# A change to a kernel

A Trainium2 kernel in raw Bass. Each change is traced through the code before it is run; then its result is given, and at the end why.

## The inputs

From the reference program:

~~~python
D_MODEL = 1024
BATCH = 1
SEQ = 256
DEPTH = 1
MIX_WIDTH = D_MODEL
HEAD_DIM = 64
SWA_Q_HEADS = 8
SWA_KV_HEADS = 2
SWA_GROUP = SWA_Q_HEADS // SWA_KV_HEADS
WINDOW = 128
BLOCK = 128
DIFF_HEADS = 4
DIFF_VDIM = 2 * HEAD_DIM
Q_BLOCK = 128
SWA_Q_COLS = SWA_Q_HEADS * HEAD_DIM
SWA_KV_COLS = SWA_KV_HEADS * HEAD_DIM
DIFF_QK_COLS = DIFF_HEADS * 2 * HEAD_DIM
DIFF_V_COLS = DIFF_HEADS * DIFF_VDIM
IN_COLS = SWA_Q_COLS + 2 * SWA_KV_COLS + 2 * DIFF_QK_COLS + DIFF_V_COLS
SWA_OUT = SWA_Q_HEADS * HEAD_DIM
DIFF_OUT = DIFF_HEADS * DIFF_VDIM
MEM_LEN = 256
CROSS_HEADS = 4
CROSS_HEAD_DIM = D_MODEL // CROSS_HEADS
D_FF = 4 * D_MODEL
ROPE_THETA = 10000.0
NORM_EPS = 1e-5
DEPTH_2 = 2
D_FF_2 = 2816
N_EVEN = (DEPTH_2 + 1) // 2
N_ODD = DEPTH_2 // 2
N_ADA = 9
EPS = 1e-6
NEG_INF = -1e30
CONV_WIDTH = 512
CONV_GROUPS = 8
CONV_TAPS = 3
MLA_HEADS = 8
MLA_NOPE = 64
MLA_ROPE = 32
MLA_V = 64
Q_LORA = 256
KV_LORA = 128
HY_IN = 3 * CONV_WIDTH + Q_LORA + KV_LORA + MLA_ROPE
def setup_inputs(seed=0):
    out = dict(first_inputs(seed))
    for name, value in second_inputs(seed + 1).items():
        if name != "x":
            out[name + "_2"] = value
    return out
def setup_inputs(seed=0):
    import zlib
    import numpy as np
    out = dict(_drawn_inputs(seed))
    spreads = {}
    factors = {'g_mix': 3.006,
     'sinks': 7.919,
     'lambda_q1': 3.711,
     'lambda_k2': 8.0,
     'g_diff': 4.324,
     'g_cross': 8.0,
     'g_mem': 8.0,
     'g_mlp': 3.185,
     'g_final': 2.747,
     'norm_g_2': 5.022,
     'final_g_2': 8.43,
     'hy_q_norm_2': 60.353,
     'hy_kv_norm_2': 64.0,
     'nsa_cmp_pe_2': 57.976,
     'nsa_gate_b_2': 64.0,
     'nsa_cmp_w1_2': 3.115}
    for name, (base, spread) in spreads.items():
        noise = np.random.default_rng([zlib.crc32(name.encode()), seed]).standard_normal(out[name].shape)
        drawn = base * np.exp(spread * noise) if base else spread * noise
        out[name] = __import__('jax').numpy.asarray(drawn.astype(out[name].dtype))
    for name, factor in factors.items():
        out[name] = (out[name] * factor).astype(out[name].dtype)
    return out
~~~

## The kernel

This version passes the check below. Parts that the changes do not touch are left out, as marked.

~~~python
import itertools
import math
from contextlib import ExitStack
import numpy as np
import concourse.bass as bass
from concourse import mybir
F32 = mybir.dt.float32
F32R = mybir.dt.float32r
I32 = mybir.dt.int32
ALU = mybir.AluOpType
ACT = mybir.ActivationFunctionType
AX = mybir.AxisListType
P = 128
S = 256
NT = S // P
D = 1024
KC = D // P
# ... lines 18 to 38 left out
NC = (S - 32) // 16 + 1
# ... lines 40 to 42 left out
class Turns:
    def __init__(self):
        self.who = []
    def add(self, who):
# ... lines 47 to 56 left out
class Plan:
# ... lines 58 to 85 left out
        self.ada_open = []
        self.ada_t = None
        self.ada_done = {}
        self.ada_closed = 0
# ... lines 90 to 100 left out
        self.slots.append(dict(n=WIDE if self.wide else RING, zc=self.zc_left))
# ... lines 102 to 106 left out
        last, zc = [None] * WIDE, None
# ... lines 108 to 143 left out
        for c0, w_, to in blocks:
# ... lines 145 to 180 left out
        last = self.groups[-1]["g"]
        return dict(w=wv, gate=gate, k0=k0, banks=[2 * ((last + 1 + nb) % 2) for nb in range(2)],
                    taken=[last - 1 + nb for nb in range(2)])
# ... lines 184 to 205 left out
        return dict(acc0=acc0, low=low, host=host, banks=[[o["banks"][nb] + tt for nb in range(2)] for tt in range(NT)], gate=o["gate"])
# ... lines 207 to 252 left out
        return dict(kind="edge_post", edge=st, splits=self.tick(b - 2, b + 1))
    def norm_stats(self, src, width, scale, shift=None, chunk0=0, eps=1e-6, to="a"):
# ... lines 255 to 261 left out
        st.update(squares=dict(self.n_squares), rstd=[self.n_rstd - 1, self.n_rstd])
        self.stage("norm_stats", **st)
        return st
    def norm_rows(self, st):
        for who in "AD":
            self.n_xn[who] += 1
        st["xn"] = dict(self.n_xn)
        self.stage("norm_rows", **st)
    def norm_turn(self, st, col0=0, width=None, **to):
        st = dict(st, col0=col0, width=width or st["width"], lo0=self.norm_rounds, hi0=self.n_hi, **to)
# ... lines 272 to 281 left out
    def gate(self, layer, m):
        self.n_gates += 1
        self.ada_needed(layer, m)
        last = max(self.ada_done[layer, 2 * m + i] for i in range(2))
        self.stage("gate", last=last, t=self.T.add("A"), need=self.x_ready, n=self.n_gates, layer=layer, m=m)
# ... lines 287 to 300 left out
    def ada_needed(self, layer, part):
        assert self.ada_closed >= layer * ADA_N + 2 * (part + 1)
    def ada_until(self, units):
        self.ada_room = units
    def ada_unit(self):
        out = []
        for m in list(self.ada_open):
            m["age"] += 1
            out += self.ada_step(m)
        latest = self.ada_open[-1] if self.ada_open else None
        if self.ada_todo and self.ada_room >= 6 and (latest is None or latest["age"] >= self.ada_every[self.ada_n % 2]):
            out += self.ada_start()
        self.ada_room -= 1
        return out
    def ada_step(self, m):
# ... lines 316 to 333 stand in the diff
            m = self.ada_open[0]
            m["age"] += 1
            out += self.ada_step(m)
        return out
    def ada_start(self):
        layer, b = self.ada_todo.pop(0)
        m = dict(layer=layer, b=b, n=self.ada_n, age=0, scores=len(self.groups), norms=self.norm_seen)
        self.ada_n += 1
        self.ada_open.append(m)
        return [("ada_in", dict(m, h=0))]
    def mlp(self, kind, w_up, w_down, n, hb, gate, name):
# ... lines 345 to 357 left out
        def up(i, fills, tts, **kw):
# ... lines 359 to 361 left out
            return ("up", dict(dict(k0=k0, nk=ups[i], u=us[i], fills=fills, tts=tts, cs=range(ups[i]),
# ... lines 363 to 368 left out
        def hid_turn(tt, fills, base):
            t = self.T.add("AD")
            return t, ("hidT", dict(tt=tt, t=t, fill=fills[tt], base=base))
        double = kind == "swiglu"
        for j in range(n):
            e, us = [], {}
            fills = [self.U.add("D"), self.U.add("D")]
            base = 2 * (j % 2) if double else 0
# ... lines 377 to 418 left out
        return dict(acc0=acc0, low=low, host=host, banks=[[2 * tt + nb for nb in range(2)] for tt in range(NT)],
                    gate=gate and (self.n_gates, gate[2]))
    def mlp_tail(self, j, down_unit, downs, t_last, fills, last_base, base, hid_turn):
        e, low, host = [], dict(splits=None, skip=0), {}
        def down(u, i, t, base, tts, free, final=False, nbs=(0, 1), **kw):
# ... lines 424 to 485 left out
    def attend(which, turned, w, gate, nest, k0=0, late=None):
# ... lines 487 to 530 left out
    for layer in range(2):
# ... lines 532 to 629 left out
def attention_groups(p, which):
# ... lines 631 to 640 left out
    else:
        for br in (0, 1):
            spec += [dict(kind="nsa", br=br, t=t, h0=h, nh=4) for t in range(NT) for h in (0, 4, 8, 12)]
        spec += [dict(kind="cmp", t=t, h0=h, nh=8) for h in (0, 8) for t in range(NT)]
# ... lines 645 to 657 left out
def attention_turns(p, spec, nest):
    inner = {}
    for i in range(len(spec) + 3):
        if 1 <= i <= len(spec):
            g = spec[i - 1]
            n = (len(g["turn"]) + 3) // 4
            g["rounds"] = [p.T.add("A") for k in range(n)]
# ... lines 665 to 667 left out
        if 2 <= i < len(spec) + 2:
            spec[i - 2]["fill"] = p.U.add("D")
# ... lines 670 to 672 left out
def build(nc, A, out):
    p = make_plan(A)
    ctx = ExitStack()
    with ctx:
        def sb(name, shape, dt=F32):
            return ctx.enter_context(nc.sbuf_tensor(name, [P] + shape, dt))
        def sem(name):
            return ctx.enter_context(nc.semaphore(name))
# ... lines 681 to 686 left out
        aT = sb("aT", [KC, S], F32R)
        aTl = sb("aTl", [KC, S], F32R)
# ... lines 689 to 691 left out
        qT = sb("qT", [8, S])
        kz = sb("kz", [12, S])
        sp = sb("sp", [2, 1024])
        pT = sb("pT", [2, 8, P])
        tmp = sb("tmp", [2, 512])
        gbc = sb("gbc", [D])
        prow = sb("prow", [4, P])
# ... lines 699 to 705 stand in the diff
        causal_r = sb("causal_r", [P], F32R)
        band_r = sb("band_r", [S], F32R)
        cmask = sb("cmask", [NT, NC])
        cneg = sb("cneg", [NT, NC])
        prm = sb("prm", [N_PRM])
        prm2 = sb("prm2", [176])
        mod = sb("mod", [2, 72])
        msc = sb("msc", [3, 8])
        cact = sb("cact", [KC])
# ... lines 715 to 736 left out
        dsk = sb("dsk", [3, 2, 4])
        sums = sb("sums", [3, 8])
        rinv = sb("rinv", [3, 8])
        rg = sb("rg", [3, 8])
# ... lines 741 to 746 stand in the diff
        wide = sb("wide", [2, UNIT], F32R)
        vcb = kz[:, 10:12, :]
        gain = kz[:, 0:4, :].rearrange("p a b -> p (a b)")
        R, Rl = [[t[:, 2 * kv:2 * kv + 2, :].rearrange("p a (b c) -> p (a b) c", c=32) for kv in range(2)]
# ... lines 751 to 756 left out
        def tbank(n):
            return ps[:, 6 + n % 2, :]
        def sbank(g):
            return ps[:, 2 * (g % 2):2 * (g % 2) + 2, :].rearrange("p a b -> p (a b)")
        w_raw = [sem(f"w_raw{i}") for i in range(RING)]
# ... lines 762 to 768 stand in the diff
        mem_loaded, small_loaded = sem("mem_loaded"), sem("small_loaded")
        prm_loaded, gain_loaded = sem("prm_loaded"), sem("gain_loaded")
        consts_set = sem("consts_set")
        cact_ready, trig_ready, ang_ready = sem("cact_ready"), sem("trig_ready"), sem("ang_ready")
        lam_sums, lam_exps = sem("lam_sums"), sem("lam_exps")
        ss_act, ss_dve, rstd_ready = sem("ss_act"), sem("ss_dve"), sem("rstd_ready")
        root_ready, back_ready = sem("root_ready"), sem("back_root_ready")
        xn_act, xn_dve, xt_ready = sem("xn_act"), sem("xn_dve"), sem("turned_scaled")
        xg_ready, out_act, out_dve = sem("xg_ready"), sem("out_act"), sem("out_dve")
        nhi_ready, nlo_ready = sem("norm_hi_ready"), sem("norm_lo_ready")
        x_ready = sem("x_ready")
        z_roped, v_done, g_done = sem("z_roped"), sem("vector_steps"), sem("pool_steps")
        s_ready, s_taken, m_ready = sem("scores_ready"), sem("scores_taken"), sem("max_ready")
        p_ready, p_mixed, o_stored = sem("probs_ready"), sem("probs_mixed"), sem("o_stored")
        r_ready = sem("act_part_ready")
        dn_ss, dn_r, dn_done = sem("diff_ss"), sem("diff_rstd"), sem("diff_normed")
        gate_kept, gbc_loaded = sem("gate_kept"), sem("gbc_loaded")
        conv_y, conv_hi = sem("conv_y"), sem("conv_hi")
        conv_done, packed, kz_zero = sem("conv_done"), sem("packed"), sem("kz_zero")
        cmp_gathered, masks_set, gdiff_ready = sem("cmp_gathered"), sem("masks_set"), sem("gdiff_ready")
        cmp_r, cmp_rhi, cmp_rlo = sem("cmp_rows"), sem("cmp_rows_hi"), sem("cmp_rows_lo")
        gl_ready, gates_ready, stored = sem("gate_logits"), sem("gates_ready"), sem("stored")
        T, U = p.T, p.U
        first_stage = p.stages[0]
        def wait_used(eng, u, j):
            kind = p.used[u(j if isinstance(j, int) else 2)][0]
            eng.wait_ge({"w": w_used, "u": u_ready, "t": t_ready, "acc": acc_done}[kind], at(j, lambda j: p.used[u(j)][1]))
        def wait_emptied(eng, turns, n, j=0):
            n_ = n(j if isinstance(j, int) else 2)
            for who, s in (("A", t_act if turns is T else u_act), ("D", t_dve if turns is T else u_dve)):
# ... lines 799 to 806 left out
        def half(t, tt, h):
# ... lines 808 to 810 left out
        def square_dst(key, st, tt, h):
            return z[:, tt, D + 512 * h:D + 512 * h + 512] if key == "g" else half(xn, tt, h)
        def wait_half(eng, st, tt, h):
            if st["acc"] is None:
# ... lines 815 to 817 left out
        def edge_args(st, c):
            kind, i = st["scale"]
            scale = prm[:, i + c:i + c + 1] if kind == "prm" else msc[:, i, c:c + 1]
            if st["shift"] is None:
                return scale, None
            layer, part_ = st["shift"]
# ... lines 824 to 913 left out
        def o_columns(st, r):
            c0 = st["chunk0"]
            if st.get("tiles"):
                return (slice(None), slice(c0, c0 + 4), slice(r * P, (r + 1) * P)), P
            return (slice(None), slice(c0 + 2 * r, c0 + 2 * r + 2), slice(None)), S
# ... lines 919 to 929 left out
        def wait_hi(act, u):
            act.wait_ge(w_raw[u % RING], arrived[u])
            if p.slots[u]["last"] is not None:
                wait_used(act, lambda j: p.slots[u]["last"], 0)
            if p.slots[u]["zc"]:
                fill, conv = p.slots[u]["zc"]
                act.wait_ge(u_ready, fill + 1)
# ... lines 937 to 942 left out
        def split_hi_half(act, units, i, first=None):
            for u in units:
                n = words(u) // 2
                c = slice(n * i, n * i + n)
# ... lines 947 to 951 left out
                elif first is not None:
                    ins.then_inc(first, 1)
        def split_lo(dve, units):
            for u in units:
                dve.wait_ge(w_hi, u + 1)
# ... lines 957 to 963 stand in the diff
            for tt in range(NT):
                sy.dma_start(x[:, tt], A["x"][0, tt * P:(tt + 1) * P, :]).then_inc(x_loaded[tt], 16)
            for u, (src, a, b, _) in enumerate(p.units):
                slot = u % RING
# ... lines 968 to 979 left out
            for tt in range(NT):
                for h in range(2):
# ... lines 982 to 985 left out
                    sy.dma_start(out[0, tt * P:(tt + 1) * P, 512 * h:512 * h + 512], half(xn, tt, h)).then_inc(stored, 16)
            sy.wait_ge(stored, 16 * 2 * NT)
        @block.tensor
        def _(pe):
# ... lines 990 to 993 left out
            def turn(t, items, rows=P):
                wait_free(pe, T, lambda j: t)
                for k, (src, col, kp) in enumerate(items):
                    m = src.shape[-1]
                    last = pe.transpose(tbank(t)[0:m, col:col + kp], src, ident[0:kp, 0:kp])
                last.then_inc(t_ready, 1)
# ... lines 1000 to 1004 left out
            def params(st):
                pe.wait_ge(consts_set, 2)
                warm(20)
                pe.wait_ge(prm_loaded, 16 * N_PRM_DMA)
                pe.wait_ge(consts_set, N_CONST)
# ... lines 1010 to 1012 left out
            def norm_turn(st):
                n, nch, c0 = st["n"], st["width"] // P, st["col0"]
                dst = norm_dst(st)
                def some(r, tt):
                    for k in range(min(2, nch - 2 * r)):
                        last = pe.transpose(tbank(st["rounds"][r])[:, k * S + tt * P:k * S + (tt + 1) * P],
# ... lines 1019 to 1026 left out
                for r, t in enumerate(st["rounds"]):
# ... lines 1028 to 1030 left out
                    some(r, 1).then_inc(t_ready, 1)
# ... lines 1032 to 1058 left out
            def linear(st):
                c0 = st["chunk0"]
                a, h = (aT, aTl), (hT, hTl)
                lhs = {"a": [a] * KC, "h": [h] * 4, "ha": [h] * 4 + [a] * 4}[st["lhs"]]
                for b, (n0, w, parts, fills, to, post) in enumerate(st["blocks"]):
# ... lines 1064 to 1066 left out
                    for i, tt in order:
                        part = parts[i]
                        u, k0, per, end = part["u"], part["k0"], part["per"], part["end"]
                        cols = slice(part["off"], part["off"] + w)
# ... lines 1071 to 1076 left out
                        if to == "conv":
                            for c in range(2):
                                cols = slice((2 * tt + c) * P, (2 * tt + c + 1) * P)
# ... lines 1080 to 1102 left out
                        for what, m in part["ev"]:
                            if what == "ada_out":
                                ada_out(m)
                            elif what == "stage":
                                handle(m)
            def handle(st):
                if st["kind"] in table:
# ... lines 1110 to 1122 stand in the diff
                    for what, e, get in events(st, j):
                        if what == "hidT":
                            tt = e["tt"]
                            wait_emptied(pe, U, lambda j: e["fill"])
                            turn(e["t"], [(hid(tt)[:, c * P:(c + 1) * P], c * P, P) for c in range(hb // P)])
                        elif what == "hidP":
                            wait_emptied(pe, U, lambda j: e["fill"])
                            turn(e["t"], [(hid(tt)[:, (2 * e["pair"] + c) * P:(2 * e["pair"] + c + 1) * P], c * S + tt * P, P)
                                          for c in range(2) for tt in range(NT)])
                        elif what == "up":
                            use(lambda j: e["u"])
                            wv, wl = [t.rearrange("p (a b) -> p a b", b=512) for t in (hi_of(e["u"]), lo_of(e["u"]))]
                            for tt in e["tts"]:
                                if e["k0"] == 0:
                                    wait_free(pe, U, lambda j: e["fills"][tt])
                                for c in e["cs"]:
                                    kc = e["k0"] + c
                                    end = kc == KC - 1
                                    if j == 0:
                                        wait_left(st, kc, tt)
                                    last = three(ubank(e["fills"][tt]), aT[:, kc, tt * P:(tt + 1) * P],
                                                 aTl[:, kc, tt * P:(tt + 1) * P], wv[:, c], wl[:, c],
                                                 kc == 0, kc == KC - 1)
# ... lines 1146 to 1149 left out
                        elif what == "down":
# ... lines 1151 to 1157 left out
                            for c, tt, nb in order:
                                kc = e["base"] + e["k0"] + c
# ... lines 1160 to 1170 left out
                        elif what == "ada_out":
                            ada_out(e)
# ... lines 1173 to 1333 left out
            def cmp_hid(st):
                for kv, (u, t) in enumerate(zip(st["units"], st["rounds"])):
# ... lines 1336 to 1342 left out
                    last.then_inc(t_ready, 1)
# ... lines 1344 to 1347 left out
            def cmp_out(st):
                kv = st["kv"]
                for t in st["rounds"]:
# ... lines 1351 to 1358 left out
                    last.then_inc(t_ready, 1)
            def gate(st):
                pe.wait_ge(t_dve, T.emptied("D", st["last"]))
# ... lines 1362 to 1368 left out
        def _(act):
# ... lines 1370 to 1398 left out
            def edge_scale(st, tt):
# ... lines 1400 to 1402 left out
                act.activation(half(xn, tt, 1), src, ACT.Copy, scale=rstd[:, n, tt:tt + 1]).then_inc(xn_act, 1)
# ... lines 1404 to 1412 left out
            def edge_columns(st, tt):
# ... lines 1414 to 1416 left out
                def first_chunk():
                    act.wait_ge(t_ready, t1 + 1)
# ... lines 1419 to 1434 left out
            def edge(st):
# ... lines 1436 to 1448 left out
                if st["acc"] is None:
# ... lines 1450 to 1452 left out
                    act.wait_ge(t_dve, 1)
                    act.activation(cact[:, :], prm[:, C_COL:C_COL + KC], ACT.Silu).then_inc(cact_ready, 1)
# ... lines 1455 to 1473 left out
            def norm_stats(st):
                n, src, dst = st["n"], src_of(st), norm_dst(st)
                wait_src(act, st, 0)
                if st["turn"] > 2:
                    act.wait_ge(t_ready, st["turn"])
# ... lines 1479 to 1498 left out
            def ada_loaded_by(m):
                if any(w["n"] == m["n"] and w["h"] == m["q0"] // 4 for w in waiting):
                    ada_ask()
            def ada_load(m):
# ... lines 1503 to 1505 left out
                if m["n"] and m["h"]:
                    act.wait_ge(ada_sum, m["n"])
                elif m["n"]:
                    act.wait_ge(ada_mid, (KC - 1) * (m["n"] - 1) + 5)
# ... lines 1510 to 1547 left out
            def mlp(st):
                nk = st["hb"] // P
                def body(j):
                    for what, e, get in events(st, j):
# ... lines 1552 to 1554 left out
                        if what == "hidT":
                            act.wait_ge(t_ready, e["t"] + 1)
# ... lines 1557 to 1559 left out
                        elif what == "hidP":
                            act.wait_ge(t_ready, e["t"] + 1)
                            act.activation(hT[:, 2 * e["pair"]:2 * e["pair"] + 2, :].rearrange("p a b -> p (a b)"),
                                           tbank(e["t"]), ACT.Copy).then_inc(t_act, 1)
# ... lines 1564 to 1582 left out
            def turns_of(st):
                for t, dst in zip(st["rounds"], transposes(st)[1]):
                    if "A" in T.who[t]:
                        act.wait_ge(t_ready, t + 1)
# ... lines 1587 to 1589 left out
            def o_T(st):
                if st["ready"] == "diff":
                    act.wait_ge(gdiff_ready, 1)
                for r, t in enumerate(st["rounds"]):
                    to, b = o_columns(st, r)
                    act.wait_ge(t_ready, t + 1)
# ... lines 1596 to 1614 left out
            def probs_out(g):
                for r, t in enumerate(g["rounds"]):
                    m = len(g["turn"][4 * r:4 * r + 4])
                    act.wait_ge(t_ready, t + 1)
                    act.activation(pT[:, g["g"] % 2, 4 * r:4 * r + m, :].rearrange("p a b -> p (a b)"),
                                   tbank(t)[:, 0:m * P], ACT.Copy).then_inc(t_act, 1)
            def attend(st):
                gs = st["groups"]
                act.wait_ge(t_ready, st["turned"][-1] + 1)
# ... lines 1624 to 1627 left out
                for i in range(len(gs) + 3):
                    if st["ahead"] <= i < len(gs):
                        exps(gs[i])
                    if 1 <= i <= len(gs):
                        g = gs[i - 1]
                        if i >= 3:
                            act.wait_ge(u_ready, gs[i - 3]["fill"] + 1)
# ... lines 1635 to 1658 left out
            def cmp_hid(st):
                for kv, t in enumerate(st["rounds"]):
                    split_hi(act, st["splits"][kv])
                    act.wait_ge(t_ready, t + 1)
                    act.activation(hid_rows[0:32, kv, :], tbank(t)[0:32, 0:P], ACT.Silu).then_inc(t_act, 1)
            def cmp_turn(st):
                for kv, t in enumerate(st["rounds"]):
                    act.wait_ge(t_ready, t + 1)
                    act.activation(hidc[:, kv, :], tbank(t)[:, 0:32], ACT.Copy).then_inc(t_act, 1)
                act.activation(dsk[:, 0, 1, 0:1], dsk[:, 0, 0, 0:1], ACT.Exp)
            def gate(st):
                act.wait_ge(t_ready, st["t"] + 1)
                if st["n"] > 1:
                    act.wait_ge(gate_kept, 16 * (st["n"] - 1))
                act.activation(grow[0:8, :], tbank(st["t"])[0:8, 0:P], ACT.Copy).then_inc(t_act, 1)
# ... lines 1674 to 1681 left out
        def _(dve):
# ... lines 1683 to 1690 left out
            def params(st):
                r0, r1 = st["rounds"]
                dve.wait_ge(t_ready, r0 + 1)
                dve.tensor_copy(prm[:, :], tbank(r0)[:, 0:N_PRM]).then_inc(t_dve, 1)
                dve.wait_ge(t_ready, r1 + 1)
                dve.tensor_copy(prm2[:, :], tbank(r1)[:, 0:176]).then_inc(t_dve, 1)
# ... lines 1697 to 1704 left out
            def edge_sum(st, tt, nb):
                acc, xs = st["acc"], half(x, tt, nb)
                if acc["gate"]:
                    dve.wait_ge(v_done, gated[tt, nb])
                    dve.tensor_tensor(xs, half(xn, tt, nb), xs, ALU.add).then_inc(x_ready, 1)
                    return
                dve.wait_ge(acc_done, acc["acc0"] + 2 * tt + nb + 1)
                dve.tensor_tensor(xs, ACC[:, acc["banks"][tt][nb], :], xs, ALU.add).then_inc(x_ready, 1)
                if st["rescale"] and tt == 0:
                    edge_gain_first(st, tt, nb)
            def edge_gain_first(st, tt, nb):
                dve.wait_ge(gain_loaded, 16)
                dve.wait_ge(x_ready, st["added"][tt][nb])
                dve.tensor_tensor(gained(tt, nb), half(x, tt, nb), gbc[:, 512 * nb:512 * nb + 512], ALU.mult).then_inc(x_ready, 1)
# ... lines 1719 to 1721 left out
            def edge_rescale(st, tt):
                n = st["g"]["n"]
                dve.wait_ge(back_ready, tt + 1)
                for h in range(2):
                    dve.tensor_scalar(half(x, tt, h), gained(tt, h), rstd[:, n, tt:tt + 1], None, ALU.mult).then_inc(x_ready, 1)
            def edge_scale(st, tt):
# ... lines 1728 to 1730 left out
                dve.tensor_scalar(half(xn, tt, 0), src, rstd[:, n, tt:tt + 1], None, ALU.mult).then_inc(xn_dve, 1)
# ... lines 1732 to 1736 left out
            def edge_q0(st, tt):
                t = st["turns"][tt][0]
                dve.wait_ge(t_ready, t + 1)
# ... lines 1740 to 1747 left out
                ins.then_inc(t_dve, 1)
                for k in range(2):
                    edge_low(st, k, 2 * k, 2, tt)
            def edge_last(st):
# ... lines 1752 to 1758 left out
                dve.tensor_scalar(half(xn, 1, 0), half(z, 1, 0), rstd[:, st["x"]["n"], 1:2], None, ALU.mult).then_inc(out_dve, 1)
            def edge_gain(st, tt, h):
                dve.wait_ge(gain_loaded, 32)
                dve.wait_ge(x_ready, st["added"][tt][h])
                dve.tensor_tensor(half(z, tt, h), half(x, tt, h), gain[:, 512 * h:512 * h + 512], ALU.mult).then_inc(xg_ready, 1)
            def edge(st):
# ... lines 1765 to 1767 left out
                if st["mod"]:
                    layer, k = st["mod"]
                    dve.wait_ge(t_dve, T.emptied("D", st["mod_last"]))
# ... lines 1771 to 1786 left out
                half = st["low"].get("half")
# ... lines 1788 to 1808 left out
            def split_lo_part(u, i, half=None):
                n = words(u) // 2
                c = slice(n * i, n * i + n)
                if half and i == 0:
                    dve.wait_ge(w_half, half)
                else:
                    dve.wait_ge(w_hi, u + 1)
                ins = dve.tensor_tensor(lo_of(u)[:, c], raw_of(u)[:, c], hi_of(u)[:, c].bitcast(F32), ALU.subtract)
# ... lines 1817 to 1830 left out
            def tables():
                dve.wait_ge(small_loaded, 16 * N_SMALL)
                for i in range(2):
                    link(dve.tensor_tensor(lam2[:, i, :], lamb[:, 2 * i, :], lamb[:, 2 * i + 1, :], ALU.mult))
                    dve.tensor_reduce(lam[:, 2 + i:3 + i], lam2[:, i, :], AX.X, ALU.add).then_inc(lam_sums, 1)
# ... lines 1836 to 1840 left out
            def norm_stats(st):
                n, src, dst = st["n"], src_of(st), norm_dst(st)
                wait_src(dve, st, 1)
                if st["turn"] > 2:
                    dve.wait_ge(t_ready, st["turn"])
# ... lines 1846 to 1851 left out
            def norm_split(st):
# ... lines 1853 to 1865 left out
                for r, t in enumerate(st["rounds"]):
                    m = min(2, w // P - 2 * r)
                    dve.wait_ge(t_ready, t + 1)
                    if st["lo0"] + r >= 2:
                        dve.wait_ge(nlo_ready, st["lo0"] + r - 1)
                    for c in range(m):
                        k = 2 * r + c
                        k += st["col0"]
                        ins = dve.tensor_scalar(tmp[:, (st["lo0"] + r) % 2, c * S:(c + 1) * S],
                                                tbank(t)[:, c * S:(c + 1) * S], prm[:, i + k:i + k + 1], None, ALU.mult)
                        if c < m - 1:
                            continue
                        ins.then_inc(t_dve, 1)
# ... lines 1879 to 1882 left out
            def rope(x1, x2, cos, sin, shape, last):
# ... lines 1884 to 1888 left out
                return [lambda: step(dve.tensor_tensor(t1, x1, cos, ALU.mult)),
# ... lines 1890 to 1893 left out
                        lambda: last(dve.tensor_tensor(x2, t1, t3, ALU.add))]
# ... lines 1895 to 1908 left out
            def ada_terms(m):
                n = m["n"]
                if n == 0 and m["q0"] == 0:
                    dve.wait_ge(cact_ready, 1)
                for q in range(m["q0"], m["q0"] + 2):
                    w, c = araw[q // 4][:, q % 4, :], cact[:, q:q + 1]
                    if q % 4 == 0:
                        dve.wait_ge(ada_loaded[q // 4], 16 * (n + 1))
                    if q == 0:
                        ins = dve.tensor_scalar(w, w, c, None, ALU.mult)
# ... lines 1919 to 1933 stand in the diff
                    dve.wait_ge(trig_ready, 1)
                    wait_emptied(dve, U, lambda j: st["side"])
                    jobs = rope_first()
                for n0, w, parts, fills, to, post in st["blocks"]:
                    if post:
                        handle(post)
                    for part in parts:
                        split_lo(dve, part["splits"])
                        for job in jobs[:2]:
                            job()
                        jobs = jobs[2:]
# ... lines 1945 to 1950 stand in the diff
                            elif what == "tables":
                                tables()
                            elif what == "stage":
                                handle(m)
                for job in jobs:
                    job()
            def mlp(st):
                nk = st["hb"] // P
                def body(j):
                    for what, e, get in events(st, j):
                        if what in ("up", "down") and not e.get("later"):
                            split_lo(dve, e["splits"])
                        if what == "hidT":
                            to, k0 = slice(e["tt"] * P, (e["tt"] + 1) * P), e["base"]
                            dve.wait_ge(t_act, T.emptied("A", e["t"]))
                            dve.tensor_tensor(hTl[:, k0:k0 + nk, to], tbank(e["t"])[:, 0:nk * P].rearrange("p (a b) -> p a b", b=P),
                                              hT[:, k0:k0 + nk, to].bitcast(F32), ALU.subtract).then_inc(t_dve, 1)
                        elif what == "hidP":
                            hi, lo = [t[:, 2 * e["pair"]:2 * e["pair"] + 2, :].rearrange("p a b -> p (a b)") for t in (hT, hTl)]
                            dve.wait_ge(t_act, T.emptied("A", e["t"]))
                            dve.tensor_tensor(lo, tbank(e["t"]), hi.bitcast(F32), ALU.subtract).then_inc(t_dve, 1)
                        elif what == "up" and e["k0"] + e["cs"][-1] == KC - 1:
                            for tt in e["tts"]:
                                dve.wait_ge(r_ready, st["r0"] + NT * j + tt + 1)
                                bank = ubank(e["fills"][tt])
                                if st["mlp"] == "relu2":
                                    ins = dve.scalar_tensor_tensor(hid(tt), bank, 0.0, part(tt), ALU.max, ALU.mult)
                                else:
                                    ins = dve.tensor_tensor(hid(tt)[:, 0:HB2], bank[:, HB2:2 * HB2],
                                                            part(tt)[:, 0:HB2], ALU.mult)
                                ins.then_inc(u_dve, 1)
                        elif what == "low" and e["i"] == 0:
                            for u in e["low"]["splits"]:
# ... lines 1984 to 1989 stand in the diff
                            handle(e)
                run_steps(dve, st, body)
            def turns_of(st):
                for t, dst in zip(st["rounds"], transposes(st)[1]):
                    if "D" in T.who[t]:
                        dve.wait_ge(t_ready, t + 1)
                        for i, (to, r0, n, c0, c1) in enumerate(dst):
                            ins = dve.tensor_copy(to, view(tbank(t)[r0:r0 + n, c0:c1], to))
                        ins.then_inc(t_dve, 1)
            def o_T(st):
                for r, t in enumerate(st["rounds"]):
                    to, b = o_columns(st, r)
                    bank = tbank(t).rearrange("p (a b) -> p a b", b=b)
                    dve.wait_ge(t_act, T.emptied("A", t))
                    if st["ready"] == "diff":
                        dve.wait_ge(gdiff_ready, 1)
                        ins = dve.scalar_tensor_tensor(aTl[to], bank, gdiff[:, 0:1], aT[to].bitcast(F32), ALU.mult, ALU.subtract)
                    else:
                        ins = dve.tensor_tensor(aTl[to], bank, aT[to].bitcast(F32), ALU.subtract)
                    ins.then_inc(t_dve, 1)
            def smax(g, prev):
# ... lines 2011 to 2013 left out
                if prev is not None and not g["psum"]:
                    dve.wait_ge(t_ready, prev["rounds"][-1] + 1)
# ... lines 2016 to 2027 left out
                else:
                    dve.tensor_tensor(s_, ps_, mask.unsqueeze(1).broadcast_to([P, nh, s_.shape[2]]),
                                      ALU.add).then_inc(s_taken, 1)
                    dve.wait_ge(s_taken, g["taken"])
                link(dve.tensor_reduce(rmax[:, b, 0:nh], s_, AX.X, ALU.max))
# ... lines 2033 to 2038 left out
                if kind == "swa":
# ... lines 2040 to 2042 left out
                    ins = dve.tensor_tensor(dsk[:, b, 0, :], sink[:, h0:h0 + 4], negm[:, b, 0:4], ALU.add)
                ins.then_inc(m_ready, 1)
            def after(g):
# ... lines 2046 to 2059 left out
                if kind == "diff":
# ... lines 2061 to 2063 left out
                    for i in range(2):
# ... lines 2065 to 2067 left out
                        ins = dve.scalar_tensor_tensor(p0, p0, rinv[:, b, 2 * i:2 * i + 1], p1, ALU.mult, ALU.add)
# ... lines 2069 to 2078 left out
            def o_out(g):
# ... lines 2080 to 2096 left out
                if to is not o:
                    dve.wait_ge(u_dve, U.emptied("D", f))
                    dve.tensor_tensor(o, o, to, ALU.add).then_inc(o_stored, 1)
            def attend(st):
                gs = st["groups"]
                dve.wait_ge(t_ready, st["turned"][-1] + 1)
# ... lines 2103 to 2106 left out
                for i in range(len(gs) + 3):
# ... lines 2108 to 2111 left out
                    if 1 <= i <= len(gs):
                        g = gs[i - 1]
                        if i >= 4:
                            dve.wait_ge(u_dve, U.emptied("D", gs[i - 4]["fill"]))
# ... lines 2116 to 2124 left out
            def diff_sums(st):
                tt = st["tt"]
                od = xn[:, tt, 512:D]
                dve.wait_ge(u_dve, U.emptied("D", st["fill"]))
                link(dve.tensor_tensor(tmp[:, tt, :], od, od, ALU.mult))
                dve.tensor_reduce(dss[:, 0, 4 * tt:4 * tt + 4], tmp[:, tt, :].rearrange("p (h d) -> p h d", d=P),
                                  AX.X, ALU.add).then_inc(dn_ss, 1)
# ... lines 2132 to 2178 left out
            def cmp_rows(st):
                wait_emptied(dve, U, lambda j: st["after"])
                dve.tensor_tensor(gates[:, :, :], z[:, :, 1792:1840], gateb[:, :].unsqueeze(1).broadcast_to([P, NT, 48]),
                                  ALU.add).then_inc(gl_ready, 1)
                wait_emptied(dve, T, lambda j: st["keys"])
                for kv in range(2):
# ... lines 2185 to 2191 left out
                    dve.tensor_tensor(blocks, blocks, prm2[:, 144 + 16 * kv:160 + 16 * kv].unsqueeze(2).broadcast_to(
                        [P, 16, 2 * NC]), ALU.add).then_inc(cmp_r, 1)
# ... lines 2194 to 2201 left out
            def cmp_out(st):
                kv = st["kv"]
                for t in st["rounds"]:
                    bank = tbank(t)
                    dve.wait_ge(t_ready, t + 1)
# ... lines 2207 to 2217 left out
                    ins.then_inc(t_dve, 1)
# ... lines 2219 to 2221 left out
            table = dict(edge=edge, edge_post=edge_post, norm_stats=norm_stats, norm_rows=norm_rows, norm_split=norm_split,
# ... lines 2223 to 2230 left out
        def _(pool):
# ... lines 2232 to 2234 left out
            def const(ins, wait=False):
                n_set[0] += 1
                ins.then_inc(consts_set, 1)
                if wait:
                    pool.wait_ge(consts_set, n_set[0])
# ... lines 2240 to 2246 stand in the diff
            const(pool.memset(cmask[:, :, :], 1.0), True)
            const(pool.affine_select(out=causal[:, P:S], in_=causal[:, P:S], compare_op=ALU.is_ge, fill=NEG, base=0,
                                     pattern=[[-1, P]], channel_multiplier=1))
            const(pool.affine_select(out=band[:, P:S], in_=band[:, P:S], compare_op=ALU.is_ge, fill=NEG, base=0,
                                     pattern=[[-1, P]], channel_multiplier=1))
            const(pool.affine_select(out=band[:, 0:P], in_=band[:, 0:P], compare_op=ALU.is_gt, fill=NEG, base=0,
                                     pattern=[[1, P]], channel_multiplier=-1))
            for tt in range(NT):
                const(pool.affine_select(out=cmask[:, tt, :], in_=cmask[:, tt, :], compare_op=ALU.is_ge, fill=0.0,
                                         base=tt * P - 31, pattern=[[-16, NC]], channel_multiplier=1), tt == 1)
            const(pool.tensor_scalar(cneg[:, :, :], cmask[:, :, :], -1.0, -NEG, ALU.add, ALU.mult))
            const(pool.memset(kz[:, :, :], 0.0))
            const(pool.memset(kcz[:, :, :], 0.0), True)
            assert n_set[0] == N_CONST
# ... lines 2261 to 2265 left out
            def root(st, tt):
                e = st["x"]
                m = ms[:, 0, tt:tt + 1]
                if st["rescale"]:
                    g, v = st["g"], ms[:, 1, tt:tt + 1]
                    pool.wait_ge(ss_act, g["squares"][tt][1])
                    g_step(pool.tensor_scalar(v, ss[:, g["n"], tt, 0:1], ss[:, g["n"], tt, 1:2], g["eps"], ALU.add, ALU.add))
                    g_step(pool.tensor_scalar(m, v, e["eps"], ss[:, e["n"], tt, 0:1], ALU.mult, ALU.add))
                pool.wait_ge(ss_act, e["squares"][tt][1])
                other = m if st["rescale"] else ss[:, e["n"], tt, 0:1]
                g_step(pool.tensor_scalar(ms[:, 0, tt:tt + 1], ss[:, e["n"], tt, 1:2], other, 0.0 if st["rescale"] else e["eps"],
                                          ALU.add, ALU.add))
# ... lines 2278 to 2287 left out
            root(p.stages[1], 1)
            small(sink[:, :], A["sinks"][0].partition_broadcast(P))
            small(gateb[:, :], A["nsa_gate_b_2"][0].partition_broadcast(P))
            for i in range(2):
# ... lines 2292 to 2297 stand in the diff
                    pool.wait_ge(squares, st["squares"][who])
                    g_step(pool.tensor_scalar(ms[:, n % 2, tt:tt + 1], ss[:, n, tt, 0:1], 1.0 / st["width"],
                                              st["eps"], ALU.mult, ALU.add))
                    pool.tensor_tensor(rstd[:, n, tt:tt + 1], ms[:, n % 2, tt:tt + 1], mhalf[:, 0:1], ALU.pow
# ... lines 2302 to 2306 left out
            def turns_less(c):
                g_step(pool.tensor_scalar(flat(kc_), flat(kk), -c, None, ALU.mult))
                g_step(pool.tensor_tensor(flat(ang), flat(kc_), flat(ang), ALU.add))
            def tables():
                pool.wait_ge(small_loaded, 16 * N_SMALL)
# ... lines 2312 to 2317 left out
                for k in range(2):
                    n = g_count(pool.tensor_scalar(flat(kk[:, k]), flat(ang[:, k]), 1 / TWO_PI, 0.25 if k == 0 else 0.0, ALU.mult, ALU.add))
                pool.wait_ge(g_done, n)
                g_step(pool.tensor_scalar(flat(kk), flat(kk), MAGIC, None, ALU.add))
                g_step(pool.tensor_scalar(flat(kk), flat(kk), -MAGIC, None, ALU.add))
                for c in (C1, C2):
                    turns_less(c)
                g_step(pool.tensor_scalar(flat(ang[:, 0]), flat(ang[:, 0]), math.pi / 2, None, ALU.add))
# ... lines 2326 to 2334 left out
            def handle(st):
                if st is p.stages[-2]:
# ... lines 2337 to 2339 left out
                elif st["kind"] == "edge":
                    if st["acc"] is None:
# ... lines 2342 to 2393 left out
~~~

## The check

Each version is built for the chip and then run in the instruction-level simulator with its race detector on. The run must end, and the outputs must be finite and agree with the reference within bounds. A version can fail by a data race, a semaphore race, a deadlock, NaN or inf, wrong values, a read of memory that it has not written, or a refusal by the build. The simulator fills memory that was never written with NaN and refuses most reads of bytes that still belong to an earlier tile.

## Change 1, to the kernel above

~~~diff
--- before.py
+++ after.py
@@ -316,18 +316,22 @@
         if m["age"] == 1:
             return [("ada_in", dict(m, h=1))]
         if 2 <= m["age"] <= 5:
-            return [("ada_q", dict(m, q0=2 * (m["age"] - 2), prev=self.ada_t))]
-        if 7 <= m["age"] <= 8:
-            return self.ada_out(m, m["age"] - 7)
+            return [("ada_q", dict(m, q0=2 * (m["age"] - 2)))]
+        if m["age"] == 6:
+            return [("ada_red", dict(m, prev=self.ada_t))]
+        if m["age"] == 7:
+            return self.ada_out(m)
         return []
-    def ada_out(self, m, half):
+    def ada_out(self, m):
+        self.ada_open.remove(m)
+        self.ada_closed += 1
+        if m["b"] % 2 == 0:
+            return []
         t = self.T.add("D")
         self.ada_t = t
-        if half:
-            self.ada_open.remove(m)
-            self.ada_closed += 1
-            self.ada_done[m["layer"], m["b"]] = t
-        return [("ada_out", dict(m, half=half, t=t))]
+        for i in range(2):
+            self.ada_done[m["layer"], m["b"] - i] = t
+        return [("ada_out", dict(m, t=t))]
     def ada_flush(self):
         out = []
         while self.ada_open:
@@ -699,7 +703,7 @@
         prm_rows, ab_rows, pe_rows = prow[:, 0, :], prow[:, 1:3, :], prow[:, 3, :]
         asum = prow[:, :, :].rearrange("p a b -> p (a b)")
         ident = sb("ident", [P])
-        ones = sb("ones", [P])
+        quad = sb("quad", [P])
         causal = sb("causal", [S])
         band = sb("band", [S])
         ident_r = sb("ident_r", [P], F32R)
@@ -741,6 +745,7 @@
         w2s = sb("w2s", [2, P])
         hidc = sb("hidc", [2, 32])
         hid_rows = sb("hid_rows", [2, P])
+        asum32 = sb("asum32", [2, 16])
         kcz = sb("kcz", [2, 2 * NC])
         with nc.sbuf_tensor("zc", [P, NT, 2048], F32) as zc:
             pass
@@ -762,7 +767,7 @@
         w_hi, w_lo, w_used, acc_done = sem("w_hi"), sem("w_lo"), sem("w_used"), sem("acc_done")
         w_half = sem("w_half")
         ada_loaded, ada_sum = [sem(f"ada_loaded{i}") for i in range(2)], sem("ada_sum")
-        ada_mid = sem("ada_terms")
+        ada_mid, ada_red, quad_set = sem("ada_terms"), sem("ada_blocks_summed"), sem("quad_set")
         t_ready, t_act, t_dve = sem("t_ready"), sem("t_act"), sem("t_dve")
         u_ready, u_act, u_dve = sem("u_ready"), sem("u_act"), sem("u_dve")
         x_loaded = [sem(f"x_loaded{i}") for i in range(NT)]
@@ -957,7 +962,7 @@
                 dve.tensor_tensor(lo_of(u), raw_of(u), hi_of(u).bitcast(F32), ALU.subtract).then_inc(w_lo, 1)
         araw = [t.rearrange("p a b -> p (a b)").rearrange("p (a b) -> p a b", b=ADA_W)
                 for t in (qT[:, :, :], pT[:, :, :, :].rearrange("p a b c -> p (a b) c"))]
-        N_PRM_DMA, N_SMALL, N_CONST = 13, 14, 15
+        N_PRM_DMA, N_SMALL, N_CONST = 13, 14, 14
         block = ctx.enter_context(nc.Block())
         @block.sync
         def _(sy):
@@ -1110,13 +1115,12 @@
                     table[st["kind"]](st)
             def ada_out(m):
                 t = m["t"]
-                pe.wait_ge(ada_sum, m["n"] + 1)
+                if m["n"] == 1:
+                    pe.wait_ge(quad_set, 5)
+                pe.wait_ge(ada_red, m["n"] + 1)
                 wait_free(pe, T, lambda j: t)
-                for c in range(2):
-                    k = 2 * m["half"] + c
-                    last = pe.matmul(tbank(t)[:, c:c + 1], asum[:, k * P:(k + 1) * P], ones[:, 0:1],
-                                     start=True, stop=True)
-                last.then_inc(t_ready, 1)
+                pe.matmul(tbank(t)[:, 0:32], quad[:, :], asum32[:, :, :].rearrange("p a b -> p (a b)"),
+                          start=True, stop=True).then_inc(t_ready, 1)
             def mlp(st):
                 hb = st["hb"]
                 def body(j):
@@ -1919,15 +1923,23 @@
                     else:
                         before = araw[(q - 1) // 4][:, (q - 1) % 4, :]
                         dve.wait_ge(ada_mid, (KC - 1) * n + q)
-                        if q == KC - 1 and m["prev"] is not None:
-                            dve.wait_ge(t_ready, m["prev"] + 1)
                         ins = dve.scalar_tensor_tensor(asum if q == KC - 1 else w, w, c, before, ALU.mult, ALU.add)
                     ins.then_inc(ada_sum if q == KC - 1 else ada_mid, 1)
+            def ada_blocks(m):
+                n = m["n"]
+                if n % 2 == 0 and m["prev"] is not None:
+                    dve.wait_ge(t_ready, m["prev"] + 1)
+                dve.wait_ge(ada_sum, n + 1)
+                dve.tensor_reduce(asum32[:, n % 2, :], asum.rearrange("p (a b) -> p a b", b=32), AX.X, ALU.add,
+                                  apply_transpose=True).then_inc(ada_red, 1)
             def ada_out(m):
                 dve.wait_ge(t_ready, m["t"] + 1)
-                c = 4 * m["b"] + 2 * m["half"]
-                dve.tensor_tensor(mod[:, m["layer"], c:c + 2], tbank(m["t"])[:, 0:2],
-                                  prm2[:, c + 72 * m["layer"]:c + 72 * m["layer"] + 2], ALU.add).then_inc(t_dve, 1)
+                c = 4 * (m["b"] - 1)
+                for q in range(4):
+                    to = slice(32 * q, 32 * q + 32)
+                    ins = dve.tensor_tensor(mod[to, m["layer"], c:c + 8], tbank(m["t"])[to, q:32:4],
+                                            prm2[to, c + 72 * m["layer"]:c + 72 * m["layer"] + 8], ALU.add)
+                ins.then_inc(t_dve, 1)
             def linear(st):
                 jobs = []
                 if st["side"] is not None:
@@ -1945,6 +1957,8 @@
                         for what, m in part["ev"]:
                             if what == "ada_q":
                                 ada_terms(m)
+                            elif what == "ada_red":
+                                ada_blocks(m)
                         for what, m in part["ev"]:
                             if what == "ada_out":
                                 ada_out(m)
@@ -1984,6 +1998,8 @@
                                 split_lo_part(u, 0, e["low"]["half"])
                         elif what == "ada_q":
                             ada_terms(e)
+                        elif what == "ada_red":
+                            ada_blocks(e)
                         elif what == "ada_out":
                             ada_out(e)
                         elif what == "stage":
@@ -2240,7 +2256,6 @@
             const(pool.memset(ident[:, :], 0.0), True)
             const(pool.affine_select(out=ident[:, :], in_=ident[:, :], compare_op=ALU.not_equal, fill=1.0, base=0,
                                      pattern=[[-1, P]], channel_multiplier=1))
-            const(pool.memset(ones[:, :], 1.0))
             const(pool.memset(mhalf[:, :], -0.5))
             const(pool.memset(causal[:, :], 0.0))
             const(pool.memset(band[:, :], 0.0))
@@ -2292,6 +2307,12 @@
                 small(w2s[:, 0, i * HD:(i + 1) * HD], A["nsa_cmp_w2_2"][0, 0])
             small(w2s[:, 1, 0:HD], A["nsa_cmp_w2_2"][0, 1])
             pool.dma_start(gbc[:, :], A["g_final"].partition_broadcast(P)).then_inc(gain_loaded, 16)
+            pool.memset(quad[:, :], 0.0).then_inc(quad_set, 1)
+            for q in range(4):
+                pool.wait_ge(quad_set, q + 1)
+                pool.affine_select(out=quad[:, :].rearrange("p (a b) -> p a b", b=32), in_=quad[:, :].rearrange("p (a b) -> p a b", b=32),
+                                   compare_op=ALU.not_equal, fill=1.0, base=-32 * q, pattern=[[0, 4], [-1, 32]],
+                                   channel_multiplier=1).then_inc(quad_set, 1)
             def rms(st):
                 n = st["n"]
                 for tt, (who, squares) in enumerate((("A", ss_act), ("D", ss_dve))):
~~~

### Trace

1. The hunks in order.
 - Plan: `ada_q` loses `prev`, a new `ada_red` comes at age 6, and one `ada_out` at age 7 replaces two. Only odd `b` takes a T turn.
 - SBUF: `ones` [128 x 128] becomes `quad`, and `asum32` [2, 16] is added.
 - Semaphores: `ada_red` and `quad_set` are new. `N_CONST` goes from 15 to 14.
 - PE `ada_out`: one 128 x 128 by 128 x 32 matmul into `tbank(t)[:, 0:32]`.
 - DVE: `ada_blocks` is new, the `t_ready` wait leaves `ada_terms`, and `ada_out` writes 4 partition slices of 8 columns. Dispatch of `ada_red` is added in `linear` and `mlp`.
 - Pool: the `ones` memset goes; `quad` is built by a memset and four selects.

2. Constant count. Printed order after the change: ident memset 1, ident select 2, `mhalf` 3, causal 4, band 5, cmask 6, causal select 7, band selects 8 and 9, cmask selects 10 and 11, cneg 12, kz 13, kcz 14. `assert n_set[0] == N_CONST` holds at 14. The early `pe.wait_ge(consts_set, 2)` still covers exactly the ident pair. No printed line still reads `ones`.

3. Contents of `quad`. The value tested is p - 32q - b over `pattern=[[0, 4], [-1, 32]]`. For q = 0, rows 0 to 31 get 1 at b = p in all four groups a; for q = 3, rows 96 to 127. So quad[k, m] = 1 where k % 32 = m % 32. The memset raises `quad_set` to 1; each select waits for q + 1, that is 1, 2, 3, 4, and the last raises it to 5. The Trainium skill's GPSIMD page warns that consecutive Pool instructions are not a barrier between cores; these waits order each one on full completion anyway. PE waits for 5 at `m["n"] == 1`, and later reads follow on the same queue.

4. Is n = 1 really the first `ada_out`? Even `b` returns `[]`. `ada_needed` counts two units per part and `mod` holds 72 columns a layer, which at 4 columns a unit is 18 units per layer. The parity of n then equals that of b if the todo list is in order; the list itself is left out. The first output is therefore b = 1, n = 1, and the guard applies.

5. Arithmetic. `asum` is 4 x 128 = 512 columns, seen as 16 blocks of 32. The reduction along X yields [128, 16], matching `asum32[:, n % 2, :]`. With the 32 x 32 transpose taken first, partition 32Q + j of block a holds the sum over the 32 partitions of quadrant Q of column 32a + j. The skill describes the DVE transpose as independent 32 x 32 blocks; it does not state how the transpose flag combines with a reduce, so this reading rests on the flag's name. The other operands agree with that reading.
 The matmul gives, at row m and column a, the sum over Q of asum32[32Q + m % 32, a], which is the full column sum of column 32a + m % 32.

6. Scatter into `mod`. Chunk k at partition p is column 128k + p = 32(4k + p // 32) + p % 32, so quadrant q needs block 4k + q. `q:32:4` gives q, q+4, ..., q+28: 8 values. Blocks 0 to 15 come from the even unit (k = 0..3), 16 to 31 from the odd one (k = 4..7). With b = 1, c = 0 and columns 0..7 are written; with b = 17, c = 64 and columns 64..71. For layer 1 the last `prm2` slice is 136:144, still before the pe part at 144. The values match the old four-column layout.

7. Legality. Matmul operands are fp32 in SBUF, and the 32 output columns fit a bank. In `ada_out` the DVE takes one PSUM and one SBUF input, starting at partitions 0, 32, 64, 96 alike, so the two-SBUF-input quadrant hang does not apply. PSUM is only read there. The reduce is SBUF to SBUF with fp32 operands. Does accumulation precision complain? Everything is fp32.

8. `asum` hazards. Unit n writes it at q = 7 with an increment of `ada_sum` to n + 1; `ada_blocks` waits for `ada_sum` n + 1, so the same-engine read-after-write is fenced, as the skill's VectorE warning requires. Can unit n + 1 overwrite before `ada_blocks(n)` reads? Even with a gap of one unit, n would be at age 6 when n + 1 is at age 5, and `for m in list(self.ada_open)` puts n first. Both run on DVE, and before its q = 7 write unit n + 1 waits for `ada_mid` at `(KC - 1) * (n + 1) + 7`, which its q = 6 term raises; that term is a DVE instruction later than `ada_blocks(n)`, so the wait covers the read. PE no longer reads `asum`, so the removed `t_ready` wait has nothing left to protect there. The initial `prow` rows are transposed in `params`, and DVE waits `r0 + 1` and `r1 + 1` before the linears.

9. `asum32` hazards. For n = 0, `prev` is None and nothing has read. n = 1 writes the other half. PE waits for `ada_red` at 2, and both halves are written. For n = 2, `prev` is the turn of n = 1, provided age 7 of n = 1 precedes age 6 of n = 2; the gap is at least one and older units step first, so `ada_t` is set. DVE waits `t_ready` prev + 1 before overwriting half 0. n = 3 writes half 1 with no wait of its own, but follows n = 2's wait on the same DVE queue. The same holds for n = 34 and 35.

10. Could n = 2's wait deadlock? In the closest case `ada_out(1)` and `ada_red(2)` share a part. In `linear`, DVE runs the `ada_red` loop first and waits for PE's matmul. That matmul needs `ada_red` at 2, raised by an earlier part, and the part's `split_lo` was already issued. `wait_free` needs an older turn emptied, which precedes this point. PE can proceed, so no cycle closes. In `mlp` the list order has `ada_out` first.

11. Turns and completion. One `T.add("D")` per pair is matched by one PE increment of `t_ready` and one `t_dve` increment on the fourth slice. The other three slices are earlier on the FIFO engine. `ada_done` is set for b and b - 1, both of which `gate` looks up. `ada_closed` reaches an even threshold only after the odd unit has emitted its output. In the flush, `ada_open[0]` steps through age 6 and 7 and is removed, so the loop ends.

12. Does Pool reach `quad` in time? Its code precedes the stage handlers; earlier it passes `root(p.stages[1], 1)`, which depends on the input edge and not on ada. No cycle appears in printed lines. The SBUF growth is 128 bytes per partition, too small to matter.

13. Weighing: no fault is established. The riskiest access is the transposing `tensor_reduce` and the overwriting of `asum32`. The second closes by `dve.wait_ge(t_ready, m["prev"] + 1)`; the first rests on block semantics consistent with `quad` and with `q:32:4`. The forecast is a pass, with the remaining doubt on that reduce form.

Verdict before the run: it passes the check (chance of passing: 76 in 100).

### Result

The version failed with a data race.

~~~text
RaceCondition: Single-core race (core 0)
WRITE(qT) without proper synchronization with prior op READ(qT) which is DVE instruction #199, but this WRITE is only synchronized with DVE instructions through #197.
Prior Instruction I-11451 : DVE TensorScalarPtr wait:S[ada_terms]>=15 out=[dt.float32@qT_set+512:[[2048, 128], [1, 512]]] in=[dt.float32@qT_set+512:[[2048, 128], [1, 512]], dt.float32@cact_set+1:[[8, 128], [1, 1]], dt.float32@qT_set:[[2048, 128], [1, 512]]] op0=AluOpType.mult reverse0=False op1=AluOpType.add reverse1=False apply_transpose=False is_tensor_scalar_addr=False is_scalar_tensor_tensor=True is_tensor_tensor_scan=False negate_second_output=False  update:S[ada_terms]++1
Current Instruction I-9027 : ACT Activation wait:S[t_ready]>=37 out=[dt.float32@qT_set:[[2048, 128], [1, 512]]] in=[dt.float32@ps_set+3072:[[4096, 128], [1, 512]], 0, 1, 0] func=ActivationFunctionType.Copy  update:S[t_act]++1
~~~

## Trying a fix

ACT's copy of turn 36 (`t_ready` >= 37) overwrites `qT` columns 0 to 511, slot 0 of `araw[0]`. The unsynchronised reader is DVE #199: its wait for 15 is `(KC - 1) * n + q` = 7 * 2 + 1, the q = 1 term of unit n = 2, which reads slot 0 as `before`. Earlier, PE's `ada_out` of every unit waited for `ada_sum` n + 1, so later PE turns, and ACT through `t_ready`, also stood after that unit's reads. `return []` for even `b` removes PE's wait along with the matmul. Likely unit 2's terms stand in a part before the turns, right behind a `split_lo`, #197. PE needs that wait again, without a matmul or turn. Restoring it at age 7 covers `qT` and `pT` for all even units, in `linear` and `mlp`.

~~~diff
--- before.py
+++ after.py
@@ -327,5 +327,5 @@
         self.ada_closed += 1
         if m["b"] % 2 == 0:
-            return []
+            return [("ada_seen", dict(m))]
         t = self.T.add("D")
         self.ada_t = t
@@ -1109,4 +1109,6 @@
                             if what == "ada_out":
                                 ada_out(m)
+                            elif what == "ada_seen":
+                                pe.wait_ge(ada_sum, m["n"] + 1)
                             elif what == "stage":
                                 handle(m)
@@ -1134,4 +1136,6 @@
                             turn(e["t"], [(hid(tt)[:, (2 * e["pair"] + c) * P:(2 * e["pair"] + c + 1) * P], c * S + tt * P, P)
                                           for c in range(2) for tt in range(NT)])
+                        elif what == "ada_seen":
+                            pe.wait_ge(ada_sum, e["n"] + 1)
                         elif what == "up":
                             use(lambda j: e["u"])
~~~

For unit 2, PE waits for `ada_sum` at 3 before later turns, so the `t_ready` increment that ACT awaits follows #199. The wait is placed where the first half's `ada_out` stood, and its increment comes from the preceding `ada_q`, so no new cycle is expected. No count or space changes. The remaining risks are left-out event code that treats the new kind differently, and the still unconfirmed transposing reduce. A pass is the likelier outcome. Chance of passing: 77 in 100.

The patched version passed the check.

The run confirms that ordering later PE turns behind `ada_sum` of the even units removes the race; the patched version was not run on a chip. The patch cures the fault: ACT gets a real order after the reads. It gives up only PE's freedom to run past an even unit's unfinished terms. Where the plan put the terms was a guess at left-out lines, which the pass does not prove.

## Why change 1 failed

The deciding rule is from the Trainium skill's overview: engines run in parallel, and unsynchronised access to the same memory is a real hazard. `araw` is the view that hides it, since one buffer holds both the modulation rows and the attention operands. Before the change these bytes were protected at second hand: ACT waited only for PE, and PE had waited for DVE. A chip could therefore overwrite the row before DVE reads it and spoil the modulation; whether its timing does so is not run.

The trace in hindsight. Step 8 stopped too early. Its conclusion on `asum` holds: PE no longer reads it, and the patched version does not restore the removed `t_ready` wait. But it examined `asum` alone. The replaced `pe.wait_ge(ada_sum, m["n"] + 1)` was never weighed for its other effect, publishing DVE progress to ACT through `t_ready`.

Step 4 had already noted that even `b` returns `[]`, so it was visible that PE no longer waits for an even unit until its odd partner. `araw` is printed as views of `qT[:, :, :]` and `pT[:, :, :, :]`, and `probs_out` on ACT writes `pT` with no wait of its own but `t_ready`. Those lines put the question; no step visited either buffer. The transposes' destinations and the placing of units are left out, so the exact pair needed the message.

The counts in steps 2, 6 and 9 recount correctly. Step 13 named the transposing reduce as the riskiest access; the patched version passed with that reduce unchanged, so the doubt was misplaced.

To carry over. When a change drops or moves a wait on one engine, list which later increments of that engine carried the order to another engine. For every buffer that the producer reads or writes before the awaited increment, aliases included, here `qT` and `pT` under `araw`, check that some other order still stands.
